# RMSNorm with scale folded into weights, then a QKV projection matmul

A Trainium2 kernel in Tile, and a series of changes to it. Each change is traced through the code, then its result is given.

The kernel multiplies gamma into the weights while it converts them to f32r in `w_b`, with the six K slices of a chunk shared between VectorE, ScalarE and GpSimd. Each 128-row tile of `x` is loaded on the sync queue, reduced to its root mean square on ScalarE, transposed by TensorE through `psum_t`, and copied into an `xT` tile. `mm` accumulates six matmuls into a `pm` bank, and `evac` scales the result by the reciprocal root mean square into `ot0` or `ot1`, alternating between VectorE and ScalarE, before a store. The first six row tiles are interleaved with the six weight chunks as `ARRIVALS` says, and the other 58 run once the weights are in place. After the setup, every call is put into `plan` with a time and issued in sorted order under `tc.manual_schedule()`, while the tracked tile accesses supply the semaphores.

## The reference

~~~python
import numpy as np
def setup_inputs():
    batch, n_heads, seq, head_dim = 8, 12, 1024, 64
    dim = n_heads * head_dim
    return {
        "x": np.random.randn(batch, seq, dim).astype(np.float32),
        "gamma": np.ones(dim, dtype=np.float32),
        "w_qkv": np.random.randn(dim, 3 * dim).astype(np.float32) * 0.1,
        "eps": np.float32(1e-5),
    }
def reference(x: np.ndarray, gamma: np.ndarray, w_qkv: np.ndarray,
              eps: float) -> np.ndarray:
    rms = np.sqrt(np.mean(x ** 2, axis=-1, keepdims=True) + eps)
    x_norm = x / rms * gamma
    return np.matmul(x_norm, w_qkv).astype(np.float32)
import numpy as _np_drawn
_drawn = setup_inputs
def setup_inputs():
    _np_drawn.random.seed(212228747)
    return _drawn()
~~~

## The kernel

This version passes the check below.

~~~python
from contextlib import ExitStack
import concourse.bass as bass
import concourse.tile as tile
from concourse import bass_utils, mybir
from concourse.masks import make_identity
from concourse._compat import with_exitstack
ARRIVALS = "wxxxwxxwxwww"
C0 = [0, 256, 2048, 512, 1024, 1536]
CHUNKS = [256, 256, 256, 512, 512, 512]
WARM = 8
@with_exitstack
def kernel_body(
    ctx: ExitStack,
    tc: tile.TileContext,
    x: bass.AP,
    gamma: bass.AP,
    w_qkv: bass.AP,
    eps: bass.AP,
    out: bass.AP,
):
    nc = tc.nc
    f32 = mybir.dt.float32
    bf16 = mybir.dt.bfloat16
    f32r = mybir.dt.float32r
    AF = mybir.ActivationFunctionType
    mult = mybir.AluOpType.mult
    xf = x.flatten_outer_dims()
    of = out.flatten_outer_dims()
    M, K = xf.shape
    Kw, N = w_qkv.shape
    assert K == Kw and sum(CHUNKS) == N
    P = 128
    KO = K // P
    MT = M // P
    NT = 512
    HEAD = ARRIVALS.count("x")
    inv_k = 1.0 / float(K)
    PARTS = [(0, 1024), (1024, N - 1024)]
    singles = ctx.enter_context(tc.tile_pool(name="singles", bufs=1))
    wst = ctx.enter_context(tc.tile_pool(name="wst", bufs=3))
    xin = ctx.enter_context(tc.tile_pool(name="xin", bufs=8))
    stats = ctx.enter_context(tc.tile_pool(name="stats", bufs=12))
    junk = ctx.enter_context(tc.tile_pool(name="junk", bufs=2))
    xTp = ctx.enter_context(tc.tile_pool(name="xTp", bufs=HEAD + 2))
    outp = ctx.enter_context(tc.tile_pool(name="outp", bufs=6))
    psum_t = ctx.enter_context(tc.tile_pool(name="psum_t", bufs=1, space=bass.MemoryType.PSUM))
    psum_mm = ctx.enter_context(tc.tile_pool(name="psum_mm", bufs=6, space=bass.MemoryType.PSUM))
    ctx.enter_context(tc.manual_schedule())
    g6 = singles.tile([KO, P], f32)
    nc.scalar.dma_start(out=g6, in_=gamma.rearrange("(ko p) -> ko p", p=P))
    eps_sb = singles.tile([P, 1], f32)
    nc.vector.memset(eps_sb, float(eps))
    warm = singles.tile([P, NT], bf16)
    nc.vector.memset(warm, 0.0)
    tbl = singles.tile([P, 1], f32)
    nc.scalar.activation(out=tbl, in_=eps_sb, func=AF.Sqrt)
    ident_f = singles.tile([P, P], f32)
    make_identity(nc, ident_f)
    g_sb = singles.tile([P, KO], f32)
    w_b = singles.tile([P, KO, N], f32r)
    wv = w_qkv.rearrange("(ko p) n -> p ko n", p=P)
    X, XT, RS, OUT, WF, PM, PT = {}, {}, {}, {}, {}, {}, {}
    def load_x(t):
        X[t] = xin.tile([P, K], f32, name="x_t")
        nc.sync.dma_start(out=X[t], in_=xf[t * P:(t + 1) * P, :])
    def load_w(c):
        n = CHUNKS[c]
        WF[c] = wst.tile([P, KO, n], f32, name=f"w_f{n}", bufs=3 if n == 256 else 1)
        nc.sync.dma_start(out=WF[c], in_=wv[:, :, C0[c]:C0[c] + n])
    def conv_w(c):
        for ko in range(KO):
            o, i, g = w_b[:, ko, C0[c]:C0[c] + CHUNKS[c]], WF[c][:, ko, :], g_sb[:, ko:ko + 1]
            if ko % 3 == 0:
                nc.vector.tensor_scalar(out=o, in0=i, scalar1=g, scalar2=None, op0=mult)
            elif ko % 3 == 1:
                nc.scalar.activation(out=o, in_=i, func=AF.Copy, scale=g, bias=0.0)
            else:
                nc.gpsimd.tensor_scalar(out=o, in0=i, scalar1=g, scalar2=1.0, op0=mult, op1=mult)
    def stat(t):
        sq = junk.tile([P, K], bf16, name="sq")
        ssq = stats.tile([P, 1], f32, name="ssq")
        nc.scalar.activation(out=sq, in_=X[t], func=AF.Square, accum_out=ssq)
        rms = stats.tile([P, 1], f32, name="rms")
        nc.scalar.activation(out=rms, in_=ssq, func=AF.Sqrt, scale=inv_k, bias=eps_sb)
        RS[t] = rms
    def recip(t):
        r = stats.tile([P, 1], f32, name="rstd")
        nc.vector.reciprocal(out=r, in_=RS[t])
        RS[t] = r
    KA = 4
    def trans_pe(t):
        PT[t] = (psum_t.tile([P, KA, P], f32, name="pta"), psum_t.tile([P, KO - KA, P], f32, name="ptb"))
        for ko in range(KO):
            o = PT[t][0][:, ko, :] if ko < KA else PT[t][1][:, ko - KA, :]
            nc.tensor.transpose(out=o, in_=X[t][:, ko * P:(ko + 1) * P], identity=ident_f)
    def copy_xT(t):
        XT[t] = xTp.tile([P, KO, P], f32r, name="xT")
        nc.vector.tensor_copy(out=XT[t][:, :KA, :], in_=PT[t][0])
        nc.scalar.copy(out=XT[t][:, KA:, :], in_=PT[t][1])
    def mm(t, n0, nl):
        PM[t, n0] = psum_mm.tile([P, NT], f32, name="pm")
        for ko in range(KO):
            nc.tensor.matmul(out=PM[t, n0][:, :nl], lhsT=XT[t][:, ko, :], rhs=w_b[:, ko, n0:n0 + nl],
                             start=(ko == 0), stop=(ko == KO - 1))
    def part(n0):
        return max(i for i, (p0, _) in enumerate(PARTS) if p0 <= n0)
    def evac(t, n0, nl, on_dve):
        h = part(n0)
        if (t, h) not in OUT:
            OUT[t, h] = outp.tile([P, PARTS[h][1]], f32, name=f"ot{h}")
        o = OUT[t, h][:, n0 - PARTS[h][0]:n0 - PARTS[h][0] + nl]
        pm = PM[t, n0]
        if on_dve:
            nc.vector.tensor_scalar(out=o, in0=pm[:, :nl], scalar1=RS[t], scalar2=None, op0=mult)
        else:
            nc.scalar.activation(out=o, in_=pm[:, :nl], func=AF.Copy, scale=RS[t], bias=0.0)
    def store(t, h, n0, nl):
        p0 = PARTS[h][0]
        nc.sync.dma_start(out=of[t * P:(t + 1) * P, n0:n0 + nl], in_=OUT[t, h][:, n0 - p0:n0 - p0 + nl])
    plan = []
    def at(time, fn, *args):
        plan.append((time, len(plan), fn, args))
    def gamma_in():
        g_ps = psum_t.tile([P, KO], f32, name="pta")
        nc.tensor.transpose(out=g_ps, in_=g6, identity=ident_f[:KO, :KO])
        nc.vector.tensor_copy(out=g_sb, in_=g_ps)
    def warm_up():
        wps = psum_mm.tile([P, NT], f32, name="pm")
        for _ in range(WARM):
            nc.tensor.matmul(out=wps, lhsT=warm[:, :P], rhs=warm, start=True, stop=True)
    US = 6 * 0.2158 / 512
    left = {}
    state = {"pe": 0.0, "flip": 0}
    def unit(t, n0, nl, ready=0.0):
        s = max(state["pe"], ready)
        state["pe"] = e = s + nl * US
        at(s, mm, t, n0, nl)
        state["flip"] ^= 1
        at(e + 0.2, evac, t, n0, nl, state["flip"])
        h = part(n0)
        left[t, h] = left.get((t, h), PARTS[h][1]) - nl
        if t == MT - 1:
            at(e + 0.9, store, t, h, n0, nl)
        elif left[t, h] == 0:
            at(e + 1.4, store, t, h, *PARTS[h])
    at(0.0, warm_up)
    at(3.0, gamma_in)
    now, xs, ws = 2.3, [], []
    for n, kind in enumerate(ARRIVALS):
        if kind == "x":
            t = len(xs)
            at(0.1 * n - 9, load_x, t)
            now += 1.02
            at(now + 0.6, trans_pe, t)
            at(now + 1.0, copy_xT, t)
            at(now + 0.1, stat, t)
            at(now + 1.6, recip, t)
            xs.append(t)
            for c in ws:
                unit(t, C0[c], CHUNKS[c], now + 1.7)
        else:
            c = len(ws)
            at(0.1 * n - 9, load_w, c)
            now += CHUNKS[c] * (2.45 / 256 if CHUNKS[c] == 256 else 4.1 / 512)
            at(now, conv_w, c)
            ws.append(c)
            for t in xs:
                unit(t, C0[c], CHUNKS[c], now + 1.0)
    n_tiles = [(i, min(NT, N - i)) for i in range(0, N, NT)]
    for t in range(HEAD, MT):
        T = state["pe"]
        at(T - 15, load_x, t)
        at(T - 3.0, trans_pe, t)
        at(T - 2.4, copy_xT, t)
        at(T - 5, stat, t)
        at(T - 3, recip, t)
        for n0, nl in n_tiles:
            unit(t, n0, nl)
    for _, _, fn, args in sorted(plan, key=lambda p: p[:2]):
        fn(*args)
_INS = ['x', 'gamma', 'w_qkv', 'eps']
_OUTS = [((8, 1024, 2304), 'float32')]
_NUMBERS = {'eps': 9.999999747378752e-06}
def kernel(**inputs):
    import numpy as _np
    import concourse.bacc as _bacc
    import concourse.tile as _tile
    from concourse import mybir as _mybir
    from concourse.bass_utils import run_bass_kernel_spmd as _run
    nc = _bacc.Bacc("TRN2", target_bir_lowering=False, num_devices=1)
    arrays, args = {}, []
    for name in _INS:
        if name in _NUMBERS:
            args.append(_NUMBERS[name])
            continue
        a = _np.ascontiguousarray(inputs[name])
        if a.dtype.kind in "iu":
            a = a.astype(_np.int64)
        arrays[f"in_{name}_dram"] = a
        args.append(nc.dram_tensor(f"in_{name}_dram", a.shape, _mybir.dt.from_np(a.dtype), kind="ExternalInput").ap())
    for i, (shape, dtype) in enumerate(_OUTS):
        dt = _mybir.dt.from_np(_np.dtype(dtype))
        args.append(nc.dram_tensor(f"out_{i}_dram", shape, dt, kind="ExternalOutput").ap())
    with _tile.TileContext(nc) as tc:
        kernel_body(tc, *args)
    r = _run(nc, [arrays], core_ids=[0])
    got = tuple(r.results[0][f"out_{i}_dram"] for i in range(len(_OUTS)))
    return got[0]
~~~

## The check

Each version is built for the chip and then run in the instruction-level simulator with its race detector on. The run must end, and the outputs must be finite and agree with the reference within bounds. A version can fail by a data race (a PSUM bank conflict among them), a semaphore race, a deadlock, NaN or inf, wrong values, a read of memory that it has not written, or a refusal by the build. The simulator fills memory that was never written with NaN and refuses most reads of bytes that still belong to an earlier tile. Tile gives a tile its slot at its first write; tiles of one tag take their slots in the order in which the code first writes them, while other ready work may be reordered; a deadlock over slots is found when the kernel is built.

## Change 1, to the kernel above

~~~diff
--- before.py
+++ after.py
@@ -121,7 +121,7 @@
     def at(time, fn, *args):
         plan.append((time, len(plan), fn, args))
     def gamma_in():
-        g_ps = psum_t.tile([P, KO], f32, name="pta")
+        g_ps = psum_t.tile([P, KO], f32, name="pt")
         nc.tensor.transpose(out=g_ps, in_=g6, identity=ident_f[:KO, :KO])
         nc.vector.tensor_copy(out=g_sb, in_=g_ps)
     def warm_up():
~~~

The change gives the `g_ps` tile in `gamma_in` the name `pt` in place of `pta`, so it no longer shares a tag with the first transpose tile. Two things are to be checked: whether `g_sb` still holds the transposed gamma before any `conv_w` reads it, and whether the tags of `psum_t` together with the six buffers of `psum_mm` fit the eight PSUM banks.

`gamma_in` is planned at 3.0 and the first `conv_w` at 2.3 + 2.45 = 4.75. In the sorted `plan`, `nc.vector.tensor_copy(out=g_sb, in_=g_ps)` therefore comes before every reader of `g_sb[:, ko:ko + 1]`, and the tracked dependency on `g_sb` makes those readers wait for it. The name of `g_ps` alters neither the transpose of `g6` nor this copy, so the first place holds.

A tile's name serves as its tag here, and each tag of `psum_t` gets its own `bufs=1` slot, padded to a whole bank. `pta` holds 4 × 128 × 4 = 2048 bytes, which is one bank. `ptb` holds 2 × 128 × 4 = 1024 bytes and takes one bank. `pt` holds 6 × 4 = 24 bytes and takes a third.

The Trainium skill's PSUM page gives eight banks of 2 KiB per partition, so five remain. A `pm` tile is 512 × 4 = 2048 bytes, and `bufs=6` asks for six banks. The total is 3 + 6 = 9 against 8, so `psum_mm` cannot be placed.

Verdict: the build refuses it.

Result: the version was refused by the build.

~~~text
ValueError: Not enough space for pool "psum_mm" with 12 kb per partition, max_allocated=0 in MemoryType.PSUM. There was 5 banks left
  Pool allocated at kernel.py:47
  line 205, in kernel: kernel_body(tc, *args)
~~~

## Change 2, to the kernel above

~~~diff
--- before.py
+++ after.py
@@ -56,10 +56,12 @@
     nc.scalar.activation(out=tbl, in_=eps_sb, func=AF.Sqrt)
     ident_f = singles.tile([P, P], f32)
     make_identity(nc, ident_f)
+    ident = singles.tile([P, P], bf16)
+    nc.vector.tensor_copy(out=ident, in_=ident_f)
     g_sb = singles.tile([P, KO], f32)
-    w_b = singles.tile([P, KO, N], f32r)
+    w_b = singles.tile([P, KO, N], bf16)
     wv = w_qkv.rearrange("(ko p) n -> p ko n", p=P)
-    X, XT, RS, OUT, WF, PM, PT = {}, {}, {}, {}, {}, {}, {}
+    X, XB, XT, RS, OUT, WF, PM, PT = {}, {}, {}, {}, {}, {}, {}, {}
     def load_x(t):
         X[t] = xin.tile([P, K], f32, name="x_t")
         nc.sync.dma_start(out=X[t], in_=xf[t * P:(t + 1) * P, :])
~~~

The change adds a bf16 identity `ident` and a dictionary `XB`, and makes the weight buffer `w_b` bf16 where it was f32r. Two things are to be checked: whether the matmul in `mm` may take `lhsT` from `XT` and `rhs` from `w_b` in the dtypes they now have, and whether the weights that `conv_w` rounds into `w_b` keep the output within bounds.

`copy_xT` allocates `XT[t] = xTp.tile([P, KO, P], f32r, name="xT")`, and both of its copies write that 4-byte dtype. `w_b` is now bf16. In `mm`, `lhsT=XT[t][:, ko, :]` is therefore f32r while `rhs=w_b[:, ko, n0:n0 + nl]` is bf16, and a matmul with a 32-bit operand must have both operands in the same dtype.

The other TensorE calls keep matching pairs: `warm_up` multiplies bf16 `warm` by itself, and `gamma_in` and `trans_pe` pair f32 data with `ident_f`. In the sorted `plan` the first `mm` is `mm(0, 0, 256)` at 7.47, after `conv_w(0)` at 4.75 and `copy_xT(0)` at 6.77. Its `ko == 0` matmul is the first mixed pair, and the first place breaks there.

At the second place, `conv_w` rounds each product of weight and gamma once, as it writes `w_b`. No output is formed from these weights, because the build refuses the first matmul that would read them.

Verdict: the build refuses it.

Result: the version was refused by the build.

~~~text
AssertionError: matmul: lhsT has dtype dt.float32r and rhs dt.bfloat16; when either input is float32 or float32r both must have the same dtype (the compiler back end fails NEFF generation with NCC_IBIR034 "Mixing of 32-bit and non-32-bit Matmult inputs not supported"); tensor_copy one operand into a tile of the other's dtype
  line 207, in kernel: kernel_body(tc, *args)
  line 182, in kernel_body: fn(*args)
  line 105, in mm: nc.tensor.matmul(out=PM[t, n0][:, :nl], lhsT=XT[t][:, ko, :], rhs=w_b[:, ko, n0:n0 + nl],
~~~

## Change 3, to the kernel above

~~~diff
--- before.py
+++ after.py
@@ -7,6 +7,7 @@
 ARRIVALS = "wxxxwxxwxwww"
 C0 = [0, 256, 2048, 512, 1024, 1536]
 CHUNKS = [256, 256, 256, 512, 512, 512]
+FIRST_XBAR = 12
 WARM = 8
 @with_exitstack
 def kernel_body(
@@ -21,7 +22,6 @@
     nc = tc.nc
     f32 = mybir.dt.float32
     bf16 = mybir.dt.bfloat16
-    f32r = mybir.dt.float32r
     AF = mybir.ActivationFunctionType
     mult = mybir.AluOpType.mult
     xf = x.flatten_outer_dims()
@@ -41,9 +41,10 @@
     xin = ctx.enter_context(tc.tile_pool(name="xin", bufs=8))
     stats = ctx.enter_context(tc.tile_pool(name="stats", bufs=12))
     junk = ctx.enter_context(tc.tile_pool(name="junk", bufs=2))
-    xTp = ctx.enter_context(tc.tile_pool(name="xTp", bufs=HEAD + 2))
-    outp = ctx.enter_context(tc.tile_pool(name="outp", bufs=6))
-    psum_t = ctx.enter_context(tc.tile_pool(name="psum_t", bufs=1, space=bass.MemoryType.PSUM))
+    xbp = ctx.enter_context(tc.tile_pool(name="xbp", bufs=4))
+    xTp = ctx.enter_context(tc.tile_pool(name="xTp", bufs=HEAD + 3))
+    outp = ctx.enter_context(tc.tile_pool(name="outp", bufs=7))
+    psum_t = ctx.enter_context(tc.tile_pool(name="psum_t", bufs=2, space=bass.MemoryType.PSUM))
     psum_mm = ctx.enter_context(tc.tile_pool(name="psum_mm", bufs=6, space=bass.MemoryType.PSUM))
     ctx.enter_context(tc.manual_schedule())
     g6 = singles.tile([KO, P], f32)
@@ -56,16 +57,18 @@
     nc.scalar.activation(out=tbl, in_=eps_sb, func=AF.Sqrt)
     ident_f = singles.tile([P, P], f32)
     make_identity(nc, ident_f)
+    ident = singles.tile([P, P], bf16)
+    nc.vector.tensor_copy(out=ident, in_=ident_f)
     g_sb = singles.tile([P, KO], f32)
-    w_b = singles.tile([P, KO, N], f32r)
+    w_b = singles.tile([P, KO, N], bf16)
     wv = w_qkv.rearrange("(ko p) n -> p ko n", p=P)
-    X, XT, RS, OUT, WF, PM, PT = {}, {}, {}, {}, {}, {}, {}
+    X, XB, XT, RS, OUT, WF, PM, PT = {}, {}, {}, {}, {}, {}, {}, {}
     def load_x(t):
         X[t] = xin.tile([P, K], f32, name="x_t")
         nc.sync.dma_start(out=X[t], in_=xf[t * P:(t + 1) * P, :])
     def load_w(c):
         n = CHUNKS[c]
-        WF[c] = wst.tile([P, KO, n], f32, name=f"w_f{n}", bufs=3 if n == 256 else 1)
+        WF[c] = wst.tile([P, KO, n], f32, name=f"w_f{n}", bufs=3 if n == 256 else 2)
         nc.sync.dma_start(out=WF[c], in_=wv[:, :, C0[c]:C0[c] + n])
     def conv_w(c):
         for ko in range(KO):
@@ -76,6 +79,9 @@
                 nc.scalar.activation(out=o, in_=i, func=AF.Copy, scale=g, bias=0.0)
             else:
                 nc.gpsimd.tensor_scalar(out=o, in0=i, scalar1=g, scalar2=1.0, op0=mult, op1=mult)
+    def cast_x(t):
+        XB[t] = xbp.tile([P, K], bf16, name="xb")
+        nc.vector.tensor_copy(out=XB[t], in_=X[t])
     def stat(t):
         sq = junk.tile([P, K], bf16, name="sq")
         ssq = stats.tile([P, 1], f32, name="ssq")
@@ -87,16 +93,16 @@
         r = stats.tile([P, 1], f32, name="rstd")
         nc.vector.reciprocal(out=r, in_=RS[t])
         RS[t] = r
-    KA = 4
     def trans_pe(t):
-        PT[t] = (psum_t.tile([P, KA, P], f32, name="pta"), psum_t.tile([P, KO - KA, P], f32, name="ptb"))
+        PT[t] = psum_t.tile([P, KO, P], bf16, name="pt")
         for ko in range(KO):
-            o = PT[t][0][:, ko, :] if ko < KA else PT[t][1][:, ko - KA, :]
-            nc.tensor.transpose(out=o, in_=X[t][:, ko * P:(ko + 1) * P], identity=ident_f)
+            nc.tensor.transpose(out=PT[t][:, ko, :], in_=XB[t][:, ko * P:(ko + 1) * P], identity=ident)
     def copy_xT(t):
-        XT[t] = xTp.tile([P, KO, P], f32r, name="xT")
-        nc.vector.tensor_copy(out=XT[t][:, :KA, :], in_=PT[t][0])
-        nc.scalar.copy(out=XT[t][:, KA:, :], in_=PT[t][1])
+        XT[t] = xTp.tile([P, KO, P], bf16, name="xT")
+        nc.vector.tensor_copy(out=XT[t], in_=PT[t])
+    def trans_dma(t):
+        XT[t] = xTp.tile([P, KO, P], bf16, name="xT")
+        nc.sync.dma_start_transpose(out=XT[t], in_=XB[t])
     def mm(t, n0, nl):
         PM[t, n0] = psum_mm.tile([P, NT], f32, name="pm")
         for ko in range(KO):
@@ -151,6 +157,7 @@
             t = len(xs)
             at(0.1 * n - 9, load_x, t)
             now += 1.02
+            at(now, cast_x, t)
             at(now + 0.6, trans_pe, t)
             at(now + 1.0, copy_xT, t)
             at(now + 0.1, stat, t)
@@ -170,8 +177,13 @@
     for t in range(HEAD, MT):
         T = state["pe"]
         at(T - 15, load_x, t)
-        at(T - 3.0, trans_pe, t)
-        at(T - 2.4, copy_xT, t)
+        if t < FIRST_XBAR:
+            at(T - 4.5, cast_x, t)
+            at(T - 3.0, trans_pe, t)
+            at(T - 2.5, copy_xT, t)
+        else:
+            at(T - 8.5, cast_x, t)
+            at(T - 7.5, trans_dma, t)
         at(T - 5, stat, t)
         at(T - 3, recip, t)
         for n0, nl in n_tiles:
~~~

The change moves weights and activations to bf16, adds `cast_x`, resizes several pools, and transposes tiles from `FIRST_XBAR` on by DMA instead of the tensor engine. Two things are to be checked: whether `trans_dma` leaves `XT` in the layout `mm` reads, and whether all tags of `psum_t` at two buffers, `gamma_in`'s `pta` included, fit the PSUM banks beside `psum_mm`.

`mm` reads `XT[t][:, ko, :]` with the 128 values of K slice `ko` on partitions and the 128 rows of `x` along the free dimension. `XB[t]` is 128 rows by 768 columns in bf16, and `XT[t]` is 128 by 6 by 128 in bf16, so each 128-column block of `XB[t]` has one transposed block as its place. `nc.sync.dma_start_transpose` issues all of these from a single queue, with a 2-byte dtype and an SBUF destination. What decides lies at the second place.

`trans_pe` now names its tile `pt`: 6 × 128 × 2 = 1536 bytes, padded to one bank. `gamma_in` still names `g_ps` `pta`: 6 × 4 = 24 bytes, also padded to one bank. `psum_t` therefore has two tags, and `bufs=2` gives each tag two slots, so the pool takes 2 × 2 = 4 banks, though `pta` is used once.

Of eight banks, four remain. `psum_mm` keeps six `pm` buffers of 512 × 4 = 2048 bytes, one bank each. 4 + 6 = 10 exceeds 8, so the build cannot place `psum_mm`.

Verdict: the build refuses it.

Result: the version was refused by the build.

~~~text
ValueError: Not enough space for pool "psum_mm" with 12 kb per partition, max_allocated=0 in MemoryType.PSUM. There was 4 banks left
  Pool allocated at kernel.py:48
  line 217, in kernel: kernel_body(tc, *args)
~~~
